# A change to a kernel

A Trainium2 kernel in raw Bass. Each change is traced through the code before it is run; then its result is given, and at the end why.

## The inputs

From the reference program:

~~~python
D_MODEL = 1024
BATCH = 1
SEQ = 2048
DEPTH = 1
DEC_BATCH = 8
DEC_SEQ = 16
PAST_LEN = 256
CHUNK = 64
CONV_WIDTH = 4
RMS_EPS = 1e-6
MIX_WIDTH = D_MODEL
LRU_WIDTH = MIX_WIDTH // 4
LRU_BLOCKS = 4
LRU_BLOCK = LRU_WIDTH // LRU_BLOCKS
LRU_C = 8.0
SSD_INNER = MIX_WIDTH // 4
SSD_HEAD_DIM = 64
SSD_HEADS = SSD_INNER // SSD_HEAD_DIM
SSD_GROUPS = 2
SSD_STATE = 128
SSD_CONV_DIM = SSD_INNER + 2 * SSD_GROUPS * SSD_STATE
GDN_WIDTH = MIX_WIDTH // 4
GDN_HEAD_DIM = 64
GDN_HEADS = GDN_WIDTH // GDN_HEAD_DIM
GDN_CONV_DIM = 3 * GDN_WIDTH
S5_WIDTH = MIX_WIDTH - LRU_WIDTH - SSD_INNER - GDN_WIDTH
S5_GROUP_CH = 16
S5_GROUPS = S5_WIDTH // S5_GROUP_CH
S5_STATE = 64
MEM_TOKENS = 256
MEM_HEADS = 4
MEM_HEAD_DIM = D_MODEL // MEM_HEADS
FFN_HIDDEN = ((8 * D_MODEL + 3 * 256 - 1) // (3 * 256)) * 256
IN_SIZES = (LRU_WIDTH, LRU_WIDTH, SSD_INNER, SSD_CONV_DIM, SSD_HEADS,
            GDN_CONV_DIM, GDN_WIDTH, GDN_HEADS, GDN_HEADS, S5_WIDTH)
IN_COLS = sum(IN_SIZES)
~~~

The reference program's inputs, by name, type and shape:

~~~text
x_prompt: float32 [1, 2048, 1024]
x_sample: float32 [8, 16, 1024]
mem_prompt: float32 [1, 256, 1024]
state_lru_h: float32 [1, 8, 256]
cache_lru_conv: float32 [1, 8, 3, 256]
state_ssd: float32 [1, 8, 4, 64, 128]
cache_ssd_conv: float32 [1, 8, 3, 768]
state_gdn: float32 [1, 8, 4, 64, 64]
cache_gdn_conv: float32 [1, 8, 3, 768]
state_s5_re: float32 [1, 8, 16, 64]
state_s5_im: float32 [1, 8, 16, 64]
cache_mem_k: float32 [1, 8, 256, 4, 256]
cache_mem_v: float32 [1, 8, 256, 4, 256]
norm_mix_g: float32 [1, 1024]
w_in: float32 [1, 1024, 2828]
w_out: float32 [1, 1024, 1024]
lru_conv_w: float32 [1, 4, 256]
lru_conv_b: float32 [1, 256]
lru_w_r: float32 [1, 4, 64, 64]
lru_b_r: float32 [1, 256]
lru_w_i: float32 [1, 4, 64, 64]
lru_b_i: float32 [1, 256]
lru_lambda: float32 [1, 256]
ssd_conv_w: float32 [1, 4, 768]
ssd_conv_b: float32 [1, 768]
ssd_dt_bias: float32 [1, 4]
ssd_a_log: float32 [1, 4]
ssd_d: float32 [1, 4]
ssd_norm_g: float32 [1, 256]
gdn_conv_w: float32 [1, 4, 768]
gdn_dt_bias: float32 [1, 4]
gdn_a_log: float32 [1, 4]
gdn_norm_g: float32 [1, 64]
s5_a_re: float32 [1, 16, 64]
s5_a_im: float32 [1, 16, 64]
s5_log_dt: float32 [1, 16]
s5_b_re: float32 [1, 16, 64, 16]
s5_b_im: float32 [1, 16, 64, 16]
s5_c_re: float32 [1, 16, 16, 64]
s5_c_im: float32 [1, 16, 16, 64]
s5_d: float32 [1, 256]
s5_w_glu: float32 [1, 256, 256]
s5_b_glu: float32 [1, 256]
norm_mem_g: float32 [1, 1024]
norm_cross_g: float32 [1, 1024]
w_cq: float32 [1, 1024, 1024]
w_ck: float32 [1, 1024, 1024]
w_cv: float32 [1, 1024, 1024]
w_co: float32 [1, 1024, 1024]
norm_ffn_g: float32 [1, 1024]
w_ffn_gate: float32 [1, 1024, 2816]
w_ffn_up: float32 [1, 1024, 2816]
w_ffn_down: float32 [1, 2816, 1024]
norm_final_g: float32 [1024]
~~~

## The kernel

This version passes the check below. Parts that the changes do not touch are left out, as marked.

~~~python
from contextlib import ExitStack
from dataclasses import dataclass, field
import numpy as np
import concourse.bass as bass
from concourse import mybir
F32 = mybir.dt.float32
F32R = mybir.dt.float32r
ACT = mybir.ActivationFunctionType
ALU = mybir.AluOpType
AX_X = mybir.AxisListType.X
P = 128
D = 1024
KD = D // P
PROMPT, SEQS, SEQ_LEN = 2048, 8, 16
TOKENS = PROMPT + SEQS * SEQ_LEN
TILES = TOKENS // P
PASSES = ((0, 2), (2, 5), (5, 8), (8, 11), (11, 14), (14, 17))
NP = len(PASSES)
CMAX = 3 * P
SL = SEQ_LEN + 3
# ... lines 21 to 24 left out
BLOCKS = (4, 4, 4, 4, 3, 3)
EPS = 1e-6
HALF = 1024
# ... lines 28 to 34 stand in the diff
TOP, TOP_S = 6, 3
def table(parts):
    out, n = {}, 0
    for name, width in parts:
        out[name] = (n, width)
        n += width
    return out, n
MIX, MIX_COLS = table([("U", P), ("L", P), ("strict", P), ("ident", P), ("levels", 7 * P), ("ct", 512), ("glu", 512),
                       ("w_r", 256), ("w_i", 256), ("ssd_d", 256)])
SMIX, SMIX_COLS = table([("Us", P), ("Ls", P), ("stricts", P), ("seqsel", SEQS)])
# ... lines 45 to 55 left out
WK = WZ1 + 2
WFS = WK + 16
WFV = WFS + 8
WO = WFV + 8
# ... lines 60 to 65 left out
def cols(p):
    return (PASSES[p][1] - PASSES[p][0]) * P
# ... lines 68 to 72 left out
class Sec:
    kind: str
    p: int = 0
    a: int = 0
    b: int = 0
    src: tuple = ()
    nf: int = 0
    w: int = -1
    f: int = 0
    hi: int = -1
    ni: int = -1
# ... lines 84 to 90 stand in the diff
    cv: int = -1
    g: int = -1
    gfree: tuple = ()
    gneed: tuple = ()
@dataclass
class Prep:
    kind: str
    p: int
    k: int
    hi: int
    ni: int
# ... lines 102 to 108 stand in the diff
        hs.append((kind, p))
        return len(hs) - 1
    def new_norm(kind, p):
        ns.append((kind, p))
        return len(ns) - 1
    def preps(kind, p, hi, ni=-1):
        return [Prep(kind, p, k, hi, ni) for k in range(KD)]
    def spread(secs, items):
        n = len(items) // len(secs)
        for i, s in enumerate(secs):
            s.preps += items[i * n:(i + 1) * n]
# ... lines 120 to 124 left out
                out.append(Sec("st", p, cols(p), tiles(p), nf=1, ni=ni))
# ... lines 126 to 139 left out
    def stage_b(p, hy):
        out = [Sec("w", p, d, 0, (("w", WO + d),), 1, hi=hy) for d in range(KD)]
        hc, ni = new_h("C", p), new_norm("C", p)
        for s in out:
            s.squares = [(ni, s.a)]
        out[-1].preps = preps("C", p, hc)
        n = prompt_at(p)[1]
        def score(h):
# ... lines 148 to 150 left out
            first = [Sec("s", p, h, 0, src, 1, hi=hc, ni=ni), Sec("st", p, P if p == 0 else 0, tiles(p), nf=1, ni=ni)]
# ... lines 152 to 169 left out
        spread(out[-4:], preps("F", p, hf, nf))
        t = 0
        last = []
# ... lines 173 to 183 left out
    secs = [Sec("begin")]
    begun = []
    h, n = new_h("A", 0), new_norm("A", 0)
    spread(secs, preps("A", 0, h, n))
    a = stage_a(0, h, n)
    windows = [("setup", len(secs), len(secs) + len(a) - 2)]
    secs += a
    h, n = new_h("M", 0), new_norm("M", 0)
    spread(secs[-1:], preps("M", 0, h, n))
    first = len(secs)
    kv = stage_kv(h, n)
# ... lines 195 to 227 stand in the diff
        f += s.nf
        s.w = secs[i - 2].w if s.kind == "s" and not s.src else w
        uses += s.src
# ... lines 231 to 237 left out
        squares = []
        for ni, k in s.squares:
            squares.append((ni, k, sq if k else -1, n))
# ... lines 241 to 259 stand in the diff
        elif s.kind == "g":
            s.ev, gev = gev, gev + 1
        elif s.kind == "z":
            s.q, q = q, q + s.nf
        elif s.kind in ("fs", "fv"):
            s.q, q = q, q + 2
        if s.kind == "u" and s.a < N_CONV:
            s.cv, cv = cv, cv + 1
        if s.kind in ("ss", "sv"):
# ... lines 269 to 276 left out
        taken = {"fs": [s.a % 2 * 2, s.a % 2 * 2 + 1], "fv": [s.a % 2 * 2, s.a % 2 * 2 + 1], "vo": range(4),
                 "so": range(4), "d": range(BLOCKS[s.a]) if s.kind == "d" else ()}.get(s.kind, ())
# ... lines 279 to 281 left out
        s.after = w
    return secs, hs, ns, uses, w_fill, fills_of_h, windows
SECS, HS, NS, USES, W_FILL, H_FILLS, WINDOWS = schedule()
N_W = len(USES)
ST_FILL = {s.ni: s.f for s in SECS if s.kind == "st"}
# ... lines 287 to 298 stand in the diff
SS_FILL = {s.a: s.f for s in SECS if s.kind == "ss"}
SP_FILL = {s.a: s.f for s in SECS if s.kind == "sp"}
SV_FILL = {s.a: s.f for s in SECS if s.kind == "sv"}
def stored(q, slot):
    return 16 * ((q + 1 - slot) // 2)
def spread_over_windows():
    plan = [0] * len(SECS)
    for name, first, end in WINDOWS:
        n = N_SETUP if name == "setup" else sections_of_mixer(name)
        at = [i for i in range(first + 2, end) if may_follow(i)]
# ... lines 309 to 316 left out
def dense_columns(i):
# ... lines 318 to 320 left out
    return {"u": KD * n, "w": KD * n, "g": KD * n, "up": KD * n, "k": KD * MEM, "sq": KD * P, "z": 2 * KD * n,
            "s": 2 * KD * P * s.nf, "vo": 8 * prompt, "so": 8 * P, "d": 2 * len(s.gneed) * n, "fs": 2048, "fv": 2048,
            "ss": 2048, "sv": 2048}.get(s.kind, 0)
def may_follow(i):
    s = SECS[i]
    return not (s.kind == "w" and s.a == KD - 1 or i + 1 < len(SECS) and SECS[i + 1].kind == "st")
CHUNK_SECTIONS, SAMPLE_SECTIONS, SCALAR_SECTIONS, N_SETUP = 21, 25, 4, 16
def sections_of_mixer(p):
# ... lines 329 to 334 stand in the diff
S_COUNT, P_COUNT, _n = {}, {}, 0
for _s in SECS:
    if _s.kind == "s":
        S_COUNT[_s.p, _s.a, _s.b] = _n
        _n += _s.nf
        P_COUNT[_s.p, _s.a] = _n
def three(eng, out, xh, xl, yh, yl, first, last):
    eng.matmul(out, xh, yh, start=first, stop=False)
    eng.matmul(out, xl, yh, start=False, stop=False)
    return eng.matmul(out, xh, yl, start=False, stop=last)
def v3(ap, a):
    return ap.rearrange("p (a b) -> p a b", a=a)
def per_head(ap, n, width=64):
# ... lines 348 to 351 left out
def evicted_at(i):
    s = SECS[i]
    if s.kind in ("u", "k", "g"):
        after = SECS[i + 1]
        return None if after.kind == "st" and after.ni == s.ni else s
    before = SECS[i - 1]
# ... lines 358 to 360 left out
def scores_at(i):
# ... lines 362 to 364 left out
    before = SECS[i - 1]
# ... lines 366 to 368 left out
for _i, _s in enumerate(SECS):
    STORED.append(_i + 1 if _s.kind in TWO_TILES else max(STORED[-1] if STORED else 0, _i - 1))
def program(nc, t):
    ctx = ExitStack()
    with ctx:
        names = iter(range(10000))
        def sb(stack, name, shape, dt=F32):
            return stack.enter_context(nc.sbuf_tensor(f"{name}_sb{next(names)}", shape, dt))
        def sem(name):
            return ctx.enter_context(nc.semaphore(name))
# ... lines 379 to 385 left out
        raw = [sb(ctx, f"raw{s}", [P, HALF_Z]) for s in range(RAWS)]
        whi = [sb(ctx, f"whi{s}", [P, HALF_Z], F32R) for s in range(SPLITS)]
        wlo = [sb(ctx, f"wlo{s}", [P, HALF_Z], F32R) for s in range(SPLITS)]
# ... lines 389 to 392 left out
        acc = sb(ctx, "acc", [P, 2, CMAX])
# ... lines 394 to 436 left out
        for name, width in dict(
                in_q=768, in_x=768, in_l=768, in_z=512, tqk=512, sqk=512, tv=256, kb=256, qd=256, wk=256, kd=256,
                cht=1024, lg=512, dec=512, decs=512, ST1=512, n8=16, tx=512, xdt=256, xw=256, dcs=512, yo=256, ys=256,
                ytm=512, th=512, la=256, lt=256, lb=256, p1=512, p2=512, p3=512, p4=512, s5y=256).items():
# ... lines 441 to 443 left out
        smix = sb(ctx, "smix", [P, SMIX_COLS])
# ... lines 445 to 451 left out
        def mc(name, j=0, n=None):
            o, width = MIX[name]
            return mixc[:, o + j:o + j + (width if n is None else n)]
        def sc(name, j=0, n=None):
            o, width = SMIX[name]
            return smix[:, o + j:o + j + (width if n is None else n)]
        ident = mc("ident")
        uc_dram = nc.dram_tensor("uc_dram", [P, U_TILES, TOKENS], F32, kind="Internal").ap()
# ... lines 460 to 475 stand in the diff
        uc_ready = sem("uc_ready")
        uc_stored = [sem(f"uc_stored{s}") for s in range(2)]
        g_hi_done, g_lo_done = sem("g_hi_done"), sem("g_lo_done")
        s_max, s_exp, p_done = sem("s_max"), sem("s_exp"), sem("p_done")
        gs_done, up_done = sem("gs_done"), sem("up_done")
        out_ready, out_stored = sem("out_ready"), sem("out_stored")
        qs_done, ps_done, pst_done = sem("qs_done"), sem("ps_done"), sem("pst_done")
        ps_max, ps_exp = sem("ps_max"), sem("ps_exp")
        kv_loaded = [sem(f"kv_loaded{s}") for s in range(KVS)]
        kv_used = sem("kv_used")
        par_loaded, const_loaded = sem("par_loaded"), sem("const_loaded")
        begun, tail_loaded = sem("begun"), sem("tail_loaded")
        sample_in, sample_stored, finals_stored = sem("sample_in"), sem("sample_stored"), sem("finals_stored")
# ... lines 489 to 492 left out
            return ld_flat[:, 0:512].rearrange("p (a b) -> p a b", a=4)
        def bank_in(eng, f):
            eng.wait_ge(full, f + 1)
# ... lines 496 to 507 stand in the diff
            bank = pe_bank(eng, s.f)
            for k in range(KD):
                if FIRST_OF_H[i]:
                    eng.wait_ge(hl_done, KD * s.hi + k + 1)
                last = three(eng, bank[:, 0:n], hi[:, k, :], lo[:, k, :], hh[:, k, 0:n], hl[:, k, 0:n],
                             k == 0, k == KD - 1)
                if H_LAST[s.hi] == i and k < KD - 1:
                    last.then_inc(h_used, 1)
            last.then_inc(full, 1)
        def pe_tokens(eng, i, s, c0, js, width):
            for j in js:
                bank = pe_bank(eng, s.f + j - js[0])
                at = slice(c0 + j * P, c0 + j * P + P)
# ... lines 521 to 527 stand in the diff
                    last = three(eng, bank[:, 0:width], hh[:, k, at], hl[:, k, at], hi, lo, k == 0, k == KD - 1)
                    if H_LAST[s.hi] == i and j == js[-1] and k < KD - 1:
                        last.then_inc(h_used, 1)
                last.then_inc(full, 1)
        def score_tiles(s):
            return range(s.b, s.b + s.nf)
        def pe_rows(eng, s, n):
# ... lines 535 to 537 left out
            for dd in range(2):
                bank = pe_bank(eng, s.f + dd)
                for k in range(kb):
                    if dd == 0 and s.b == 0:
                        eng.wait_ge(g_lo_done, s.gneed[k])
                    at = slice(dd * P, dd * P + P)
                    last = three(eng, bank[:, 0:n], hi[:, k, at], lo[:, k, at], g_hi[:, k, 0:n], g_lo[:, k, 0:n],
                                 k == 0, k == kb - 1)
                last.then_inc(full, 1)
        def pe_fold_scores(eng, s):
            hi, lo = (v3(w, 2) for w in pe_weights(eng, s))
            eng.wait_ge(g_lo_done, s.gneed[1])
            for j in range(2):
                bank = pe_bank(eng, s.f + j)
                for dd in range(2):
                    at = slice((2 * j + dd) * P, (2 * j + dd + 1) * P)
# ... lines 554 to 557 left out
                last.then_inc(full, 1)
        def pe_fold_values(eng, s):
            hi, lo = (v3(w, 2) for w in pe_weights(eng, s))
            eng.wait_ge(g_lo_done, s.gneed[1])
            for mt in range(2):
                bank = pe_bank(eng, s.f + mt)
                for e in range(2):
                    k = s.a % 2 * 2 + e
                    last = three(eng, bank[:, 0:512], g_hi[:, k, mt * P:mt * P + P], g_lo[:, k, mt * P:mt * P + P],
                                 hi[:, e, :], lo[:, e, :], e == 0, e == 1)
# ... lines 568 to 577 stand in the diff
                last = eng.matmul(bank[:, 0:n], ones[:], a[:, 0:n], start=True, stop=True)
            for j in range(cols_):
                last = eng.matmul(bank[:, n + j:n + j + 1], a[:, j * P:j * P + P], ones[:, 0:1], start=True, stop=True)
            last.then_inc(full, 1)
        def pe_turn_p(eng, s):
            n = prompt_at(s.p)[1]
            eng.wait_ge(p_done, P_COUNT[s.p, s.a])
            for mt in range(2):
# ... lines 586 to 588 left out
                last.then_inc(full, 1)
        def pe_sample_scores(eng, s):
            eng.wait_ge(qs_done, 2 * s.a + 2)
            bank = pe_bank(eng, s.f)
            for j in range(SEQS):
# ... lines 594 to 600 left out
                if j == SEQS - 1:
                    last.then_inc(full, 1)
# ... lines 603 to 605 left out
        def pe_sample_turn(eng, s):
# ... lines 607 to 612 left out
            last.then_inc(full, 1)
        def pe_sample_values(eng, s):
# ... lines 615 to 617 left out
            for j in range(SEQS):
# ... lines 619 to 626 left out
                if j == SEQS - 1:
                    last.then_inc(full, 1)
# ... lines 629 to 631 left out
        def pe_section(eng, i):
# ... lines 633 to 654 left out
            elif s.kind == "st":
# ... lines 656 to 661 left out
                pe_sample_turn(eng, s)
            elif s.kind == "sv":
# ... lines 664 to 674 stand in the diff
                    eng.wait_ge(full, ST_FILL[ni - 2] + 1)
                eng.activation(acc[:, ni % 2, 0:width], src, ACT.Square).then_inc(sq_done, 1)
            else:
                if sq >= 2:
                    eng.wait_ge(sq_used, sq - 1)
                eng.activation(sqb[:, sq % 2, 0:width], src, ACT.Square).then_inc(sq_done, 1)
        def h_gain(kind, k):
            return 1.0 if kind == "Y" else pcol({"A": "g_mix", "M": "g_mem", "C": "g_cross", "F": "g_ffn"}[kind], k)
        def h_cols(item):
            return MEM if item.kind == "M" else cols(item.p)
        def h_source(item):
# ... lines 686 to 697 stand in the diff
                eng.wait_ge(full, H_FILLS[item.hi - 1])
            eng.activation(hh[:, item.k, 0:n], src, ACT.Copy, scale=h_gain(item.kind, item.k)).then_inc(hh_done, 1)
# ... lines 700 to 703 left out
        def act_unit(eng, s):
            eng.wait_ge(g_scaled if s.kind == "g" else ev_done, s.ev + 1)
            if s.kind == "g":
                out = gs[:, s.a % 2, 0:cols(s.p)]
                eng.activation(out, out, ACT.Silu).then_inc(g_gated, 1)
                return
            if s.kind == "k":
                eng.wait_ge(full, s.gfree[0])
                eng.activation(g_hi[:, s.a % 4, 0:MEM], uc[:, s.q % 2, 0:MEM], ACT.Copy).then_inc(g_hi_done, 1)
# ... lines 713 to 731 left out
        def act_second(eng, i):
            s = evicted_at(i) if i >= 0 else None
            if s is not None and s.cv >= 0:
                out = uc[:, s.q % 2, 0:cols(s.p)]
                eng.wait_ge(conv_done, s.cv + 1)
# ... lines 737 to 740 left out
        def act_exp(eng, s):
            if s.a < 2:
                end = Q_END[min(s.p + 1, NP - 1)]
                eng.wait_ge(uc_stored[0], stored(end, 0))
                eng.wait_ge(uc_stored[1], stored(end, 1))
            else:
                eng.wait_ge(full, PT_FILL[s.p, s.a - 2] + 2)
            first = score_tiles(s)[0]
            for j in score_tiles(s):
                o, at, bank = s.a % 2 * 3 + j, prompt_at(s.p)[0] // P + j, (s.f + j - first) % 3
                eng.wait_ge(s_max, S_COUNT[s.p, s.a, s.b] + j - first + 1)
# ... lines 752 to 755 left out
        def act_section(eng, i):
            s = SECS[i]
            before = SECS[i - 1].after if i else 0
# ... lines 759 to 773 left out
            if s.kind == "z":
                for j in range(tiles(s.p)):
# ... lines 776 to 779 left out
                    at = cols(s.p) + j
                    eng.activation(out[:, 0:256], bank[:, 0:256], ACT.Silu,
                                   scale=rstd[:, s.ni % 2, at:at + 1]).then_inc(uc_ready, 1)
                    eng.drain().then_inc(free[(s.f + j) % 3], 1)
            elif s.kind in ("fs", "fv"):
                eng.wait_ge(g_lo_done, sum(o.kind == "k" for o in SECS[:i]))
                for j in range(2):
                    out = act_slot(eng, s.q + j)
                    bank = bank_in(eng, s.f + j)
                    eng.activation(out, bank, ACT.Copy).then_inc(uc_ready, 1)
                    eng.drain().then_inc(free[(s.f + j) % 3], 1)
            elif s.kind == "pt":
                wide = prompt_at(s.p)[1] * P
                for mt in range(2):
                    bank = bank_in(eng, s.f + mt)
                    eng.wait_ge(full, s.gfree[mt])
                    eng.activation(g_hi[:, s.a % 2 * 2 + mt, 0:wide], bank[:, 0:wide], ACT.Copy).then_inc(g_hi_done, 1)
            elif s.kind == "ss":
                eng.wait_ge(ps_max, s.a + 1)
                if s.a:
                    eng.wait_ge(full, SP_FILL[s.a - 1] + 1)
# ... lines 801 to 805 left out
            elif s.kind == "sp":
                bank = bank_in(eng, s.f)
                if s.a:
                    eng.wait_ge(full, SV_FILL[s.a - 1] + 1)
                eng.activation(pr[:, 4:6, :].rearrange("p a b -> p (a b)"), bank, ACT.Copy).then_inc(pst_done, 1)
                eng.drain().then_inc(free[s.f % 3], 1)
            elif s.kind == "sv":
                bank = bank_in(eng, s.f)
                for e in range(2):
                    eng.wait_ge(full, s.gfree[e])
                    eng.activation(g_hi[:, s.a % 2 * 2 + e, 0:P], bank[:, e * P:e * P + P],
                                   ACT.Copy).then_inc(g_hi_done, 1)
            elif s.kind == "up":
                eng.wait_ge(up_done, HID * s.p + s.a + 1)
                eng.wait_ge(full, s.gfree[0])
                eng.activation(g_hi[:, s.a - sum(BLOCKS[:s.b]), 0:n], gf[:, s.a % 2, 0:n], ACT.Copy).then_inc(g_hi_done, 1)
# ... lines 822 to 834 stand in the diff
                eng.wait_ge(sq_done, count + 1)
                eng.drain()
                a = acc[:, ni % 2, 0:width]
                eng.tensor_tensor(a, a, sqb[:, sq % 2, 0:width], ALU.add).then_inc(sq_used, 1)
        def dve_low(eng, item):
            n, src = h_cols(item), h_source(item)
            low, high = hl[:, item.k, 0:n], hh[:, item.k, 0:n].bitcast(F32)
            eng.wait_ge(hh_done, KD * item.hi + item.k + 1)
            if item.kind == "Y":
                eng.tensor_tensor(low, src, high, ALU.subtract).then_inc(hl_done, 1)
            else:
                eng.scalar_tensor_tensor(low, src, h_gain(item.kind, item.k), high, ALU.mult,
                                         ALU.subtract).then_inc(hl_done, 1)
        def dve_preps(eng, items):
# ... lines 849 to 863 stand in the diff
            scale = rstd[:, s.ni % 2]
            if s.kind == "g":
                eng.tensor_tensor(gs[:, s.a % 2, 0:n], bank[:, 0:n], scale[:, 0:n], ALU.mult).then_inc(g_scaled, 1)
# ... lines 867 to 884 left out
            up = u[:, SEQS * SL:SEQS * SL + 3 + P]
# ... lines 886 to 893 left out
        def dve_taps(eng, s):
            eng.wait_ge(tap_done, s.cv + 1)
            n = cols(s.p)
            u, out = ust[:, s.q % 2], uc[:, s.q % 2]
            for tap in (1, 2, 3):
                wc = pcol("conv_w", tap * N_CONV + s.a)
                if s.p == 0:
                    us = u[:, 0:SEQS * SL].rearrange("p (s c) -> p s c", s=SEQS)
                    o = SEQS * SL + tap
                    so = v3(out[:, 0:P], SEQS)
# ... lines 904 to 960 left out
        def dve_section(eng, i):
            s = SECS[i]
            before = SECS[i - 1].after if i else 0
# ... lines 964 to 977 left out
            if s.kind == "z" and s.a == 0:
                for j in range(tiles(s.p)):
                    bank = bank_in(eng, s.f + j)
                    at = n + j
                    eng.tensor_scalar(raw12[:, s.p % 2, j, :], bank[:, 256:256 + N_SMALL],
                                      rstd[:, s.ni % 2, at:at + 1], None, ALU.mult).then_inc(r12_done, 1)
            elif s.kind == "w":
# ... lines 985 to 988 left out
                eng.tensor_tensor(x[:, s.a, 0:n], x[:, s.a, 0:n], bank[:, 0:n], ALU.add).then_inc(x_done, 1)
                eng.drain().then_inc(free[s.f % 3], 1)
            elif scores_at(i) is not None:
                s = scores_at(i)
                for j in score_tiles(s):
# ... lines 994 to 997 left out
                    at = prompt_at(s.p)[0] // P + j
                    eng.scalar_tensor_tensor(soft[:, o, 1:2], soft[:, o, 0:1], -1.0, score_c[:, at:at + 1], ALU.mult,
                                             ALU.mult).then_inc(s_max, 1)
            elif s.kind in ("vo", "so", "d"):
                c0, wide = {"vo": (prompt_at(s.p)[0], prompt_at(s.p)[1] * P), "so": (0, P), "d": (0, n)}[s.kind]
                for dd in range(2):
# ... lines 1004 to 1010 stand in the diff
                    eng.wait_ge(full, SS_FILL[s.a - 2] + 1)
                elif s.b == 0:
# ... lines 1013 to 1023 left out
            elif s.kind == "up":
                eng.wait_ge(gs_done, HID * s.p + s.a + 1)
                bank = bank_in(eng, s.f)
# ... lines 1027 to 1067 stand in the diff
                elif src[0] == "w_z0":
                    ap = t["w_z0"][src[1]]
                elif src[0] == "ws":
# ... lines 1071 to 1088 stand in the diff
                else:
                    if item.k == 0:
                        for out in ("y_l", "y_x", "y_s", "y_g"):
                            eng.wait_ge(ms[out], 16 * PASSES[item.p][1])
                    src = y_dram[:, item.k, t0:t0 + n]
                eng.dma_start(ldb[:, item.ld % LDS, 0:n], src).then_inc(ld_loaded[item.ld % LDS], 16)
        def sp_stores(eng, i):
            s = evicted_at(i) or SECS[i]
            t0, n = PASSES[s.p][0] * P, cols(s.p)
# ... lines 1098 to 1125 left out
        def sp_x(eng, p):
            if p:
                eng.wait_ge(out_stored, 16 * KD * p)
# ... lines 1129 to 1132 left out
        def after_mixer(s):
            return bool(s.preps) and s.preps[0].kind == "Y"
        def sp_section(eng, i):
            s = SECS[i]
            before = SECS[i - 1].after if i else 0
            if i == 0:
                sp_weights(eng, 0, RAWS)
                sp_tiles(eng, s.preps)
# ... lines 1141 to 1146 stand in the diff
                sp_stores(eng, i)
            if i:
                sp_tiles(eng, s.preps[LDS:])
# ... lines 1150 to 1156 stand in the diff
                    sp_x(eng, s.p)
                if s.p == 0:
                    eng.wait_ge(uc_stored[0], stored(Q_KV, 0))
                    eng.wait_ge(uc_stored[1], stored(Q_KV, 1))
            elif s.kind in ("ss", "sv"):
                for j in range(SEQS):
                    k = s.kv + j
                    if k >= KVS:
                        eng.wait_ge(kv_used, k - KVS + 1)
                    elif k == 2:
                        eng.wait_ge(hl_done, KD * HS.index(("Y", 0)) + KD)
# ... lines 1168 to 1174 stand in the diff
            turn=2, bu=2, dec_g=1, ch=2, dec_s=1, kq=1, gates=1, turnx=1, score=1, st_t=1, xl=(6, 3), yl=(6, 3),
            ssdy=1, ssdst=(1, 0), s5o=2, glu=1, uw=1, ws=1, ob=1, gst=(1, 0), ytr=2, yt=(0, 1), share=(0, 1), stp=(0, 4),
            tqk=3, nr=1, dec_x=2, txs=1, chs=2, th=1, la=1, yo=1, yos=(0, 1), lsq=1, sts=1, uws=1, rs=1, gsq=1, grs=1,
# ... lines 1178 to 1182 left out
        ms = {k: sem("m_" + k) for k in list(per_chunk) + ["in_q", "in_x", "in_l", "in_z", "y_l", "y_x", "y_s", "y_g"]}
        tok_pe, tok_act, tok_dve, tok_exp = sem("tok_pe"), sem("tok_act"), sem("tok_dve"), sem("tok_exp")
        setup_act, setup_dve, setup_pe = sem("setup_act"), sem("setup_dve"), sem("setup_pe")
        state_done = sem("state_done")
        class Chunk:
# ... lines 1188 to 1198 left out
            def before(self, name):
# ... lines 1200 to 1210 left out
        def head(name, h, width=64):
# ... lines 1212 to 1251 left out
        def pe_chunk(eng, k):
# ... lines 1253 to 1320 left out
            if k.sample:
                for g in range(2):
                    for s in range(SEQS):
                        o = 256 + g * P + s * SEQ_LEN
                        at = slice(s * SEQ_LEN, (s + 1) * SEQ_LEN)
# ... lines 1326 to 1378 left out
            if k.sample:
                for s in range(SEQS):
                    for src in range(2):
                        for h in range(4):
                            r = slice(h % 2 * 64, h % 2 * 64 + 64)
                            at = slice(h // 2 * P + s * SEQ_LEN, h // 2 * P + (s + 1) * SEQ_LEN)
# ... lines 1385 to 1483 left out
        def act_chunk(eng, k):
            k.need("turn", 1)
            eng.activation(m["tqk"], banks[:, 3, :], ACT.Copy).then_inc(ms["tqk"], 1)
            eng.activation(m["sqk"], banks[:, 3, :], ACT.Square).then_inc(ms["tqk"], 1)
            k.need("turn", 2)
            eng.activation(m["tv"], banks[:, 4, 0:256], ACT.Copy).then_inc(ms["tqk"], 1)
# ... lines 1490 to 1495 left out
            for b in range(2):
                k.need("ch", b + 1)
                eng.activation(cht[:, 4 * b:4 * b + 4, :].rearrange("p a t -> p (a t)"), banks[:, 3 + b, :],
                               ACT.Copy).then_inc(ms["chs"], 1)
# ... lines 1500 to 1519 left out
            eng.activation(m["ST1"], banks[:, 3, :], ACT.Copy).then_inc(ms["sts"], 1)
            yield
            k.need("turnx")
            eng.activation(m["tx"], banks[:, 4, :], ACT.Copy).then_inc(ms["txs"], 1)
# ... lines 1524 to 1529 left out
            if k.sample:
                eng.activation(m["yo"], banks[:, 7, 256:512], ACT.Copy).then_inc(ms["yos"], 1)
# ... lines 1532 to 1703 left out
        def dve_bu(eng, k, j, bank_a, bank_b):
            k.need("bu", j + 1)
            for dst, src, part in (("p1", 0, 0), ("p2", 1, 1), ("p3", 1, 0), ("p4", 0, 1)):
                at = slice(src * 256, src * 256 + 256)
# ... lines 1708 to 1718 left out
        def dve_scan(eng, k, j):
# ... lines 1720 to 1723 left out
            if k.sample:
# ... lines 1725 to 1731 left out
                for part, src in enumerate((p1, p3)):
                    first = v4(k, src[:])[:, :, :, 0]
# ... lines 1734 to 1774 left out
        def gdn_state(eng, state, j, r, total, bank):
            for half in range(2):
                at = slice(half * 64, half * 64 + 64)
# ... lines 1778 to 1800 left out
        def dve_chunk(eng, k):
# ... lines 1802 to 1869 left out
            for j in range(2):
                for s in range(k.seqs):
                    o = slice(j * P + s * k.len, j * P + (s + 1) * k.len)
                    first = lru_hs[:, j, s:s + 1] if k.sample else lru_h[:, j:j + 1]
# ... lines 1874 to 2294 left out
def blocks(w):
    k = w.shape[0] // P
    out = []
    for j in range(0, w.shape[1], HALF // 4 if k > 2 else HALF // 2):
        part = w[:, j:j + (HALF // 4 if k > 2 else HALF // 2)].reshape(k, P, -1).transpose(1, 0, 2).reshape(P, -1)
        out.append(np.concatenate([part, np.zeros((P, HALF - part.shape[1]), np.float32)], axis=1))
    return out
def lay_out(a):
# ... lines 2303 to 2324 left out
    at = 0
# ... lines 2326 to 2347 left out
    for i, part in enumerate(("re", "im")):
# ... lines 2349 to 2379 left out
    for part, name in enumerate(("s5_b_re", "s5_b_im")):
# ... lines 2381 to 2393 left out
OUTPUTS = dict(y_t=[P, KD, TOKENS], p_mem_kt=[D, MEM], p_mem_vt=[D, MEM], p_ssd=[P, 256], p_gdn=[P, 256],
# ... lines 2395 to 2413 left out
def kernel(**inputs):
# ... lines 2415 to 2419 left out
    t.update((name, nc.dram_tensor(name, shape, F32, kind="ExternalOutput").ap()) for name, shape in OUTPUTS.items())
# ... lines 2421 to 2423 left out
~~~

## The check

Each version is built for the chip and then run in the instruction-level simulator with its race detector on. The run must end, and the outputs must be finite and agree with the reference within bounds. A version can fail by a data race, a semaphore race, a deadlock, NaN or inf, wrong values, a read of memory that it has not written, or a refusal by the build. The simulator fills memory that was never written with NaN and refuses most reads of bytes that still belong to an earlier tile.

## Change 1, to the kernel above

~~~diff
--- before.py
+++ after.py
@@ -28,7 +28,7 @@
 N_SMALL = 12
 HALF_Z = HALF + 4 * N_SMALL
 RAWS, SPLITS, LDS, KVS = 3, 4, 3, 3
-SPLIT_AHEAD, LOAD_AHEAD = 2, 4
+SPLIT_AHEAD, LOAD_AHEAD, KEPT_AHEAD = 2, 4, 2
 N_CONV, GATE, DU, U_TILES = 14, 14, 16, 18
 U_ORDER = tuple(range(8, 14)) + tuple(range(2, 8)) + (0, 1, 14, 15, 16, 17)
 LEVELS = (1, 2, 4, 8, 16, 32, 64)
@@ -84,7 +84,6 @@
     q: int = -1
     preps: list = field(default_factory=list)
     squares: list = field(default_factory=list)
-    sums: list = field(default_factory=list)
     after: int = 0
     kv: int = -1
     ev: int = -1
@@ -102,7 +101,6 @@
     ld: int = -1
     sq: int = -1
     n: int = -1
-    pn: int = -1
 def schedule():
     hs, ns = [], []
     def new_h(kind, p):
@@ -195,33 +193,45 @@
     h, n = new_h("A", 1), new_norm("A", 1)
     spread(kv[-4:], preps("A", 1, h, n))
     secs += kv + stage_a(1, h, n)
-    windows.append((0, first, len(secs) - 1))
+    windows.append((0, first, len(secs) - 2))
     for p in range(NP):
         hy = new_h("Y", p)
         if p < NP - 1:
             spread(secs[-1:], preps("Y", p, hy))
         else:
-            spread(secs[-4:], preps("Y", p, hy))
+            spread([s for s in secs if s.kind == "d"][-4:], preps("Y", p, hy))
         first = len(secs)
         b = stage_b(p, hy)
         secs += b
         last = [secs[-4 + i] for i in range(4)]
         if p + 2 < NP:
             h, n = new_h("A", p + 2), new_norm("A", p + 2)
-            spread(last, preps("A", p + 2, h, n))
+            ups = [s for s in b if s.kind == "up"]
+            spread(ups[8:8 + KD], preps("Q", p + 2, -1, n))
+            spread(last, preps("A", p + 2, h))
             a = stage_a(p + 2, h, n)
         else:
             a = []
         fin = new_norm("final", p)
-        for s in last:
-            s.sums = [(fin, 2 * s.b), (fin, 2 * s.b + 1)]
         st = Sec("st", p, cols(p), 0, nf=1, ni=fin)
-        end = Sec("final", p)
-        a = a[:5] + [st, end] + a[5:] if a else [st, end]
+        end = [Sec("final", p, k) for k in range(0, KD, 2)]
+        if a:
+            units = [s for s in a if s.kind == "u"]
+            for k in range(KD):
+                units[1 + k].squares = [(fin, k)]
+            at = a.index(units[9]) + 1
+            a[at:at] = [st]
+            for e, u in zip(end, units[10:]):
+                at = a.index(u) + 1
+                a[at:at] = [e]
+        else:
+            for s in last:
+                s.squares = [(fin, 2 * s.b), (fin, 2 * s.b + 1)]
+            a = [st] + end
         secs += a
         if p + 1 < NP:
-            windows.append((p + 1, first, len(secs) - (1 if p + 2 < NP else 8)))
-    w = f = ld = sq = n = q = kvn = ev = cv = g = pn = gev = 0
+            windows.append((p + 1, first, len(secs) - (2 if p + 2 < NP else 11)))
+    w = f = ld = sq = n = q = kvn = ev = cv = g = gev = 0
     uses, w_fill, fills_of_h, slot_fill, slot_tile = [], [], {}, {}, {}
     for i, s in enumerate(secs):
         s.f = f
@@ -241,19 +251,12 @@
             sq, n = sq + (k > 0), n + 1
         s.squares = squares
         for x in s.preps:
-            if x.kind in "AMY":
+            if x.kind in "AMYQ":
                 x.ld, ld = ld, ld + 1
-            if x.kind == "A" and x.p >= 2:
-                x.pn, pn = pn, pn + 1
-            elif x.kind in "AM":
+            if x.kind in "AMQ" and x.ni >= 0:
                 x.n, n = n, n + 1
                 if x.k:
                     x.sq, sq = sq, sq + 1
-        sums = []
-        for ni, k in s.sums:
-            sums.append((ni, k, pn))
-            pn += 1
-        s.sums = sums
         if s.kind in ("u", "k"):
             s.q, q = q, q + 1
             s.ev, ev = ev, ev + 1
@@ -287,12 +290,10 @@
 LD_PREP = {x.ld: x for s in SECS for x in s.preps if x.ld >= 0}
 N_LD = len(LD_PREP)
 H_LAST = {s.hi: i for i, s in enumerate(SECS) if s.hi >= 0}
-SQ_COUNT, SUM_COUNT = {}, {}
+SQ_COUNT = {}
 for _s in SECS:
     SQ_COUNT.update((ni, sq + 1) for ni, k, sq, n in _s.squares if k)
     SQ_COUNT.update((x.ni, x.sq + 1) for x in _s.preps if x.sq >= 0)
-    SUM_COUNT.update((ni, pn + 1) for ni, k, pn in _s.sums)
-    SUM_COUNT.update((x.ni, x.pn + 1) for x in _s.preps if x.pn >= 0)
 Q_END = [max(s.q + s.nf for s in SECS if s.kind == "z" and s.p == p) for p in range(NP)]
 Q_KV = max(s.q + 2 for s in SECS if s.kind in ("fs", "fv"))
 PT_FILL = {(s.p, s.a): s.f for s in SECS if s.kind == "pt"}
@@ -329,6 +330,21 @@
     n = tiles(p) * CHUNK_SECTIONS + SCALAR_SECTIONS
     return n + SAMPLE_SECTIONS - CHUNK_SECTIONS if p == 0 else n
 PLAN = spread_over_windows()
+def is_kept(src):
+    if src[0] == "w":
+        return src[1] < WK or WO <= src[1] < WO + KD
+    return True
+W_SPLIT, W_KEPT, W_LOAD, KEPT = [], [], [], {}
+for _src in USES:
+    _first = _src not in KEPT
+    if _first and is_kept(_src):
+        KEPT[_src] = len(KEPT)
+    W_SPLIT.append(sum(n >= 0 for n in W_SPLIT) if _first else -1)
+    W_KEPT.append(KEPT[_src] if _first and is_kept(_src) else -1)
+    W_LOAD.append(-1 if _first else KEPT[_src])
+def in_slot(table, n):
+    return sum(table[k] >= 0 for k in range(n % SPLITS, n + 1, SPLITS))
+W_KEPT_USE = {k: n for n, k in enumerate(W_KEPT) if k >= 0}
 W_WIDTH = [HALF_Z if src[0] == "w_z0" else HALF for src in USES]
 LD_LOADS = {n: n // LDS + 1 for n in range(N_LD)}
 R12_COUNT = [first for first, _ in PASSES]
@@ -460,16 +476,19 @@
         z_dram = nc.dram_tensor("z_dram", [TOKENS, 512], F32, kind="Internal").ap()
         y_dram = nc.dram_tensor("y_dram", [P, KD, TOKENS], F32, kind="Internal").ap()
         ws_dram = nc.dram_tensor("ws_dram", [HEADS, 2, P, HALF], F32, kind="Internal").ap()
+        kept_dram = nc.dram_tensor("kept_dram", [len(KEPT), 2, P, HALF_Z], F32R, kind="Internal").ap()
         vo_dram = nc.dram_tensor("vo_dram", [2, 4, P, 4, 256], F32, kind="Internal").ap()
         full = sem("bank_full")
         free = [sem(f"bank_free{b}") for b in range(3)]
         raw_loaded = [sem(f"raw_loaded{s}") for s in range(RAWS)]
         w_hi_done, w_lo_done = sem("w_hi_done"), sem("w_lo_done")
+        w_kept = [sem(f"w_kept{s}") for s in range(SPLITS)]
+        w_loaded = [sem(f"w_loaded{s}") for s in range(SPLITS)]
         ld_loaded = [sem(f"ld_loaded{s}") for s in range(LDS)]
         sq_done, sq_used = sem("sq_done"), sem("sq_used")
         rms_done, rstd_done = sem("rms_done"), sem("rstd_done")
         hh_done, hl_done, h_used = sem("hh_done"), sem("hl_done"), sem("h_used")
-        sum_done, g_scaled, g_gated = sem("sum_done"), sem("g_scaled"), sem("g_gated")
+        g_scaled, g_gated = sem("g_scaled"), sem("g_gated")
         x_loaded, x_done = sem("x_loaded"), sem("x_done")
         ev_done, tap_done, conv_done = sem("unit_evicted"), sem("tap_done"), sem("conv_done")
         r12_done = sem("r12_done")
@@ -496,12 +515,22 @@
             return banks[:, f % 3]
         def x_count(p, stage, d):
             return 24 * p + 8 * stage + d + 1
+        def weights_in(eng, n):
+            if W_LOAD[n] >= 0:
+                eng.wait_ge(w_loaded[n % SPLITS], 32 * in_slot(W_LOAD, n))
+            else:
+                eng.wait_ge(w_lo_done, W_SPLIT[n] + 1)
+        def slot_free(eng, n):
+            if n >= SPLITS:
+                eng.wait_ge(full, W_FILL[n - SPLITS])
+                if W_KEPT[n - SPLITS] >= 0:
+                    eng.wait_ge(w_kept[n % SPLITS], 32 * in_slot(W_KEPT, n - SPLITS))
         def pe_bank(eng, f):
             if f >= 3:
                 eng.wait_ge(free[f % 3], f // 3)
             return banks[:, f % 3]
         def pe_weights(eng, s):
-            eng.wait_ge(w_lo_done, s.w + 1)
+            weights_in(eng, s.w)
             return whi[s.w % SPLITS][:, 0:HALF], wlo[s.w % SPLITS][:, 0:HALF]
         def pe_columns(eng, i, s, n):
             hi, lo = (v3(w, KD) for w in pe_weights(eng, s))
@@ -521,7 +550,7 @@
                 for k in range(KD):
                     n = s.w + k // 4
                     if k % 4 == 0:
-                        eng.wait_ge(w_lo_done, n + 1)
+                        weights_in(eng, n)
                     if FIRST_OF_H[i] and j == js[0]:
                         eng.wait_ge(hl_done, KD * s.hi + k + 1)
                     hi, lo = (w[n % SPLITS][:, k % 4 * width:k % 4 * width + width] for w in (whi, wlo))
@@ -568,10 +597,7 @@
                 last.then_inc(full, 1)
         def pe_stats(eng, s):
             n, cols_ = s.a, s.b
-            if s.ni in SUM_COUNT:
-                eng.wait_ge(sum_done, SUM_COUNT[s.ni])
-            else:
-                eng.wait_ge(sq_used, SQ_COUNT[s.ni])
+            eng.wait_ge(sq_used, SQ_COUNT[s.ni])
             bank = pe_bank(eng, s.f)
             a = acc[:, s.ni % 2]
             if n:
@@ -664,11 +690,13 @@
                 pe_sample_values(eng, s)
         def act_splits(eng, now, upto):
             for n in range(now, upto):
-                eng.wait_ge(raw_loaded[n % RAWS], 16 * (n // RAWS + 1))
-                if n >= SPLITS:
-                    eng.wait_ge(full, W_FILL[n - SPLITS])
+                m = W_SPLIT[n]
+                if m < 0:
+                    continue
+                eng.wait_ge(raw_loaded[m % RAWS], 16 * (m // RAWS + 1))
+                slot_free(eng, n)
                 width = W_WIDTH[n]
-                eng.activation(whi[n % SPLITS][:, 0:width], raw[n % RAWS][:, 0:width], ACT.Copy).then_inc(w_hi_done, 1)
+                eng.activation(whi[n % SPLITS][:, 0:width], raw[m % RAWS][:, 0:width], ACT.Copy).then_inc(w_hi_done, 1)
         def act_square(eng, src, ni, k, sq, width):
             if k == 0:
                 if ni >= 2:
@@ -686,12 +714,14 @@
             return (x[:, item.k] if item.kind in "CF" else ldb[:, item.ld % LDS])[:, 0:h_cols(item)]
         def act_prep(eng, item):
             n, src = h_cols(item), h_source(item)
-            if item.kind in "AMY":
+            if item.kind in "AMYQ":
                 eng.wait_ge(ld_loaded[item.ld % LDS], 16 * LD_LOADS[item.ld])
             else:
                 eng.wait_ge(x_done, x_count(item.p, 0 if item.kind == "C" else 1, item.k))
             if item.n >= 0:
                 act_square(eng, src, item.ni, item.k, item.sq, n)
+            if item.kind == "Q":
+                return
             if item.hi and item.k < KD - 1:
                 eng.wait_ge(h_used, (KD - 1) * (item.hi - 1) + item.k + 1)
             elif item.hi:
@@ -822,13 +852,17 @@
             for item in s.preps:
                 act_prep(eng, item)
             for ni, k, sq, count in s.squares:
-                eng.wait_ge(x_done, x_count(s.p, 0 if s.kind == "w" else 1, k))
-                act_square(eng, x[:, k, 0:n], ni, k, sq, n)
+                kind, p = NS[ni]
+                eng.wait_ge(x_done, x_count(p, ("C", "F", "final").index(kind), k))
+                act_square(eng, x[:, k, 0:cols(p)], ni, k, sq, cols(p))
         def dve_splits(eng, now, upto):
             for n in range(now, upto):
-                eng.wait_ge(w_hi_done, n + 1)
+                m = W_SPLIT[n]
+                if m < 0:
+                    continue
+                eng.wait_ge(w_hi_done, m + 1)
                 width = W_WIDTH[n]
-                eng.tensor_tensor(wlo[n % SPLITS][:, 0:width], raw[n % RAWS][:, 0:width],
+                eng.tensor_tensor(wlo[n % SPLITS][:, 0:width], raw[m % RAWS][:, 0:width],
                                   whi[n % SPLITS][:, 0:width].bitcast(F32), ALU.subtract).then_inc(w_lo_done, 1)
         def dve_square(eng, ni, k, sq, count, width):
             if k:
@@ -849,15 +883,16 @@
             for item in items:
                 if item.n >= 0:
                     dve_square(eng, item.ni, item.k, item.sq, item.n, h_cols(item))
-                dve_low(eng, item)
+                if item.kind != "Q":
+                    dve_low(eng, item)
         def dve_norm_tail(eng, s):
             dve_preps(eng, [item for item in s.preps if item not in before_adds(s)])
             for ni, k, sq, count in s.squares:
-                dve_square(eng, ni, k, sq, count, cols(s.p))
+                dve_square(eng, ni, k, sq, count, cols(NS[ni][1]))
         def before_adds(s):
             return s.preps[:-1] if s.kind == "w" else []
         def at_once(s):
-            return s.kind == "st" or s.kind == "w" and s.a == KD - 1 or bool(s.squares) and s.b == 3
+            return s.kind == "st" or s.kind == "w" and s.a == KD - 1 or s.kind in ("vo", "so", "d") and bool(s.squares) and s.b == 3
         def dve_unit(eng, s):
             n = cols(s.p)
             bank = bank_in(eng, s.f)
@@ -1004,7 +1039,7 @@
                     bank = bank_in(eng, s.f + dd)
                     out = x[:, 2 * s.b + dd, c0:c0 + wide]
                     eng.tensor_tensor(out, out, bank[:, 0:wide], ALU.add).then_inc(free[(s.f + dd) % 3], 1)
-                    if s.squares or s.sums:
+                    if s.kind != "d" or s.a == len(BLOCKS) - 1:
                         eng.drain().then_inc(x_done, 1)
             elif s.kind == "sq":
                 if s.a >= 2:
@@ -1027,41 +1062,37 @@
                 eng.tensor_tensor(gf[:, s.a % 2, 0:n], gs[:, s.a % 2, 0:n], bank[:, 0:n], ALU.mult).then_inc(up_done, 1)
                 eng.drain().then_inc(free[s.f % 3], 1)
             elif s.kind == "final":
-                ni = SECS[i - 1].ni
-                for k in range(KD):
+                ni = NS.index(("final", s.p))
+                for k in (s.a, s.a + 1):
                     eng.scalar_tensor_tensor(x[:, k, 0:n], x[:, k, 0:n], pcol("g_final", k), rstd[:, ni % 2, 0:n],
                                              ALU.mult, ALU.mult).then_inc(out_ready, 1)
             if at_once(SECS[i]):
                 dve_norm_tail(eng, SECS[i])
-        def pool_sum(eng, src, ni, k, width):
-            a = acc[:, ni % 2, 0:width]
-            if k == 0:
-                eng.wait_ge(full, ST_FILL[ni - 2] + 1)
-                eng.tensor_tensor(a, src, src, ALU.mult)
-            else:
-                sq = smix[:, 0:width]
-                eng.tensor_tensor(sq, src, src, ALU.mult)
-                eng.drain()
-                eng.tensor_tensor(a, a, sq, ALU.add)
-            eng.drain().then_inc(sum_done, 1)
         def pool_section(eng, i):
             unit = evicted_at(i)
             if unit is not None and unit.kind == "g":
                 g = gs[:, unit.a % 2, 0:cols(unit.p)]
                 eng.wait_ge(g_gated, unit.ev + 1)
                 eng.tensor_tensor(g, g, rstd[:, unit.ni % 2, 0:cols(unit.p)], ALU.mult).then_inc(gs_done, 1)
-            s = SECS[i]
-            for item in s.preps:
-                if item.pn >= 0:
-                    eng.wait_ge(ld_loaded[item.ld % LDS], 16 * LD_LOADS[item.ld])
-                    pool_sum(eng, h_source(item), item.ni, item.k, h_cols(item))
-            for ni, k, pn in s.sums:
-                eng.wait_ge(x_done, x_count(s.p, 2, k))
-                pool_sum(eng, x[:, k, 0:cols(s.p)], ni, k, cols(s.p))
+        def sp_kept(eng, n):
+            slot_free(eng, n)
+            first = W_KEPT_USE[W_LOAD[n]]
+            eng.wait_ge(w_kept[first % SPLITS], 32 * in_slot(W_KEPT, first))
+            for part, w in enumerate((whi, wlo)):
+                eng.dma_start(w[n % SPLITS][:, 0:W_WIDTH[n]],
+                              kept_dram[W_LOAD[n], part, :, 0:W_WIDTH[n]]).then_inc(w_loaded[n % SPLITS], 16)
+        def sp_keep(eng, n):
+            eng.wait_ge(w_lo_done, W_SPLIT[n] + 1)
+            for part, w in enumerate((whi, wlo)):
+                eng.dma_start(kept_dram[W_KEPT[n], part, :, 0:W_WIDTH[n]],
+                              w[n % SPLITS][:, 0:W_WIDTH[n]]).then_inc(w_kept[n % SPLITS], 16)
         def sp_weights(eng, now, upto):
             for n in range(now, upto):
-                if n >= RAWS:
-                    eng.wait_ge(w_lo_done, n - RAWS + 1)
+                m = W_SPLIT[n]
+                if m < 0:
+                    continue
+                if m >= RAWS:
+                    eng.wait_ge(w_lo_done, m - RAWS + 1)
                 src = USES[n]
                 if src[0] == "w":
                     ap = t["w"][src[1]]
@@ -1071,18 +1102,19 @@
                     ap = ws_dram[src[1], src[2]]
                 else:
                     ap = vo_dram[src[1], src[2]].rearrange("p k c -> p (k c)")
-                eng.dma_start(raw[n % RAWS][:, 0:W_WIDTH[n]], ap).then_inc(raw_loaded[n % RAWS], 16)
+                eng.dma_start(raw[m % RAWS][:, 0:W_WIDTH[n]], ap).then_inc(raw_loaded[m % RAWS], 16)
         def sp_tiles(eng, items):
             for item in items:
-                if item.kind not in "AMY":
+                if item.ld < 0:
                     continue
                 if item.ld >= LDS:
                     last = LD_PREP[item.ld - LDS]
-                    eng.wait_ge(hl_done, KD * last.hi + last.k + 1)
-                    if last.pn >= 0:
-                        eng.wait_ge(sum_done, last.pn + 1)
+                    if last.kind == "Q":
+                        eng.wait_ge(sq_done, last.n + 1)
+                    else:
+                        eng.wait_ge(hl_done, KD * last.hi + last.k + 1)
                 n, t0 = h_cols(item), PASSES[item.p][0] * P
-                if item.kind == "A":
+                if item.kind in "AQ":
                     src = t["x_t"][:, item.k, t0:t0 + n]
                 elif item.kind == "M":
                     src = t["mem_t"][:, item.k, :]
@@ -1141,6 +1173,12 @@
             elif after_mixer(s):
                 sp_tiles(eng, s.preps[:LDS])
             sp_weights(eng, min(N_W, before + LOAD_AHEAD) if i else RAWS, min(N_W, s.after + LOAD_AHEAD))
+            for n in range(min(N_W, before + KEPT_AHEAD) if i else 0, min(N_W, s.after + KEPT_AHEAD)):
+                if W_LOAD[n] >= 0:
+                    sp_kept(eng, n)
+            for n in range(before, s.after):
+                if W_KEPT[n] >= 0:
+                    sp_keep(eng, n)
             for j in range(STORED[i - 1] if i else 0, max(STORED[i - 1] if i else 0, i if s.kind in TWO_TILES else i - 1)):
                 sp_stores(eng, j)
             if s.kind in TWO_TILES:
@@ -1150,7 +1188,7 @@
             if i + 1 < len(SECS) and not after_mixer(SECS[i + 1]):
                 sp_tiles(eng, SECS[i + 1].preps[:LDS])
             n, t0 = cols(s.p), PASSES[s.p][0] * P
-            if s.kind == "z" and s.a == 0 and s.p >= 2:
+            if s.kind == "u" and s.b == 16 and s.p >= 2:
                 sp_x(eng, s.p - 1)
             elif s.kind == "w" and s.a == 0:
                 if s.p in (0, NP - 1):
@@ -1168,7 +1206,7 @@
                     src = t["k_cache_t" if s.kind == "ss" else "v_cache"][s.a, j]
                     eng.dma_start(kv_slot(k), v3(src, 4)).then_inc(kv_loaded[k % KVS], 16)
             elif s.kind == "final":
-                for k in range(KD):
+                for k in (s.a, s.a + 1):
                     eng.wait_ge(out_ready, KD * s.p + k + 1)
                     eng.dma_start(t["y_t"][:, k, t0:t0 + n], x[:, k, 0:n]).then_inc(out_stored, 16)
         per_chunk = dict(
~~~

### Trace

1. Hunks in diff order.
 - Constants: KEPT_AHEAD=2. Sec.sums and Prep.pn removed.
 - schedule(): Y preps of the last pass go to the last four `d`; A norm squares become "Q" preps on `up` 8..15; final squares move to `u` units 1..8 of stage_a(p+2), the `st` goes after units[9], four `final` sections after units 10..13; the windows after setup leave out more sections at the end (2 for 1, 11 for 8).
 - Numbering: Q gets ld, n and sq; sums lose theirs. SUM_COUNT removed.
 - W_SPLIT, W_KEPT, W_LOAD, KEPT, in_slot, W_KEPT_USE are new.
 - kept_dram (DRAM, F32R), semaphores w_kept[4] and w_loaded[4] are new; sum_done is removed.
 - weights_in and slot_free; pe_weights, pe_tokens, pe_stats use them or sq_used.
 - act_splits and dve_splits index raw by m; act_prep returns for Q; squares take their pass and stage from NS.
 - dve_preps, dve_norm_tail, at_once.
 - The x_done condition in `vo`/`so`/`d`.
 - `final` handles two columns per section; pool_sum removed.
 - sp_kept, sp_keep, sp_weights, sp_tiles, sp_section, the sp_x trigger, final stores.

2. Source tables. Is every non-first use present in KEPT? `_first = _src not in KEPT`: a source outside is_kept (WK..WO-1, or from WO+KD up) is never put in KEPT, so each of its uses is a split. A kept source goes in on its first use, and `W_LOAD` then reads `KEPT[_src]`. No KeyError. W_SPLIT numbers 0,1,2.. over splits only. Closed.

3. Raw ring. Split m is in raw[m%3], and SP waits `w_lo_done, m - RAWS + 1`. For m=3 that is 1, so split 0's subtraction is done, and it followed ACT's copy through w_hi_done. raw_loaded waits 16*(m//3+1), one load per slot in flight. Closed.

4. Kept store. sp_keep waits `w_lo_done, W_SPLIT[n] + 1`, which covers wlo, and whi through w_hi_done. Two DMAs add 16 each to w_kept[n%4]. Can use n+4 overwrite the slot first? `slot_free(eng, n)` waits `32*in_slot(W_KEPT, n-SPLITS)` when n-4 was kept. For n=4 with use 0 kept that is 32, the full count of both copies, and the next keep of that slot follows the split that waited for it. The Trainium skill's DMA page says only the full count means landed; here no second pair is in flight on the semaphore. Closed.

5. Kept load. It waits slot_free and the first use's w_kept, then adds 32 to w_loaded[n%4]. PE waits `32*in_slot(W_LOAD, n)`. The slot's next load waits full at W_FILL[n], after PE's wait. Source and destination are both F32R, so HWDGE needs no cast. Closed.

6. Does SP wait for itself? In one section the order is raw loads to after+4, kept loads to after+2, then keeps of [before, after). The furthest raw load, use after+3, waits for a split at or before use after, which needs the keep of use after-4. The printed consumers use at most two weights per section (pe_tokens: `n = s.w + k // 4`, k<8), so after-4 < before and that keep was issued in an earlier section. A kept load of n<after+2 needs full for a use below after-2, at most in the section before. No cycle is seen in the printed lines. The src lists of some sections are left out.

7. Q preps. ldb reuse: `if last.kind == "Q": wait_ge(sq_done, last.n + 1)`. The only reader of a Q tile is act_square, which increments sq_done in n order. A preps without ni have n=-1 and only scale and subtract; hl_done covers them. Closed.

8. acc slots. Norm numbers: A0=0, M=1, A1=2, C0=3, F0=4, A2=5, final0=6, C1=7. A2 (slot 1) starts at `up` 8 and waits for `ST_FILL[ni - 2]`, C0's sums. final0 (slot 0) waits for F0's sums. C1 waits for A2's. Closed. The finals sit after units 10..13 and the x reload for the next pass is triggered by `u` with b == 16; how b is set for units is left out.

9. x_done. The wait value is `24 * p + 8 * stage + d + 1`: a pass must produce exactly 8 for `w`, 8 for attention output, 8 for the FFN. The old condition was `if s.squares or s.sums`. The new one is `if s.kind != "d" or s.a == len(BLOCKS) - 1`. For `d`, the last group has four sections of two, giving 8. For `vo` and `so`, every section now increments. How many are there? vo_dram is `[2, 4, P, 4, 256]`: four column blocks of 256 make the 1024 columns, and one block contracts four tiles of 128 = 512 rows. Four heads times 256 memory tokens are 1024 rows, so two groups are needed. `pt` writes `g_hi[:, s.a % 2 * 2 + mt]`, two heads filling four slots, which agrees, and `vo` takes range(4). Each group walks b=0..3 with x column `2*s.b + dd`, so it alone gives 8 increments, and two groups give 16. The sample `so` sections in pass 0 add more.

10. Could only the last group matter? Each section does `eng.tensor_tensor(out, out, bank..., ALU.add)` on x, so x column 0 is final only after the last group's b=0. Its squares go with the last four sections, as `at_once` (squares and b == 3) and `spread(out[-4:], preps("F", p, hf, nf))` show.

11. Values for pass 0. After the eight `w` sections x_done=8. If a `vo` section comes first, its b=0 brings it to 10; the same holds for `so`. By the end of any first group it is 16. ACT's F square for k=0 waits x_count(0,1,0)=9, and for k=7 it waits 16. All eight thresholds are met by the first group. In the last group DVE still waits for `full`, then rewrites x[:, 0]; ACT's `activation(sqb or acc, x[:, k])` needs nothing from that addition. ACT reads x[:, 0] while DVE may be adding into it: nothing printed orders the two. The F prep, `wait_ge(x_done, x_count(item.p, 1, item.k))`, reads x just as early.

12. Does a later wait on ACT's path close it? Besides x_done, Act squares and preps take sq_used, h_used and `full` at older fills, which concern acc, sqb and hh. sq_used shows that DVE has added sqb into acc before ACT overwrites sqb; it does not order ACT's read of x after DVE's add in the last group. Left-out lines of the act section could hold bank waits, yet `full` for a fill says nothing of DVE's add of that same fill. The excess also carries on: pass 0 ends with at least 32 increments, so pass 1's C waits from 25 up are partly met before pass 1 begins, and the `final` squares are early too.

13. Ranking. The x_done surplus is structural and holds on every schedule: F normalization in pass 0 reads x unordered with DVE's writes. The race detector should meet it before values are compared. Wrong values are the second outcome, a hang is unlikely since the waits are only met too soon. The kept-weight traffic closed. Forecast: a data race on x between ACT reads and DVE additions.

Verdict before the run: it fails with a data race (chance of passing: 8 in 100).

### Result

The version was refused by the build.

~~~text
ValueError: only gpsimd can initiate dmas that cast (dtypes that differ, or float32r to float32r), but attempted to cast in_=AP(tensor=SBTensorHandle(name='whi0_sb9', shape=VecI64([128, 1072]), dtype=dt.float32r, base_partition=0, manual_sbuf_range=None, manual_base_name=None, donated_from=None), offset=0, ap=[[1072, 128], [1, 1024]], const_val=None, runtime_checks=(), dep_tracking_offset=None) to out=AP(tensor=DRamTensorHandle(name='kept_dram', shape=VecI64([46, 2, 128, 1072]), dtype=dt.float32r, base_partition=0, manual_sbuf_range=None, manual_base_name=None, donated_from=None), offset=0, ap=[[1072, 128], [1, 1024]], const_val=None, runtime_checks=(), dep_tracking_offset=None)
  line 2313, in _: weave(sp, sp_section, sp_mixer)
  line 2274, in weave: section(eng, i)
  line 1181, in sp_section: sp_keep(eng, n)
  line 1087, in sp_keep: eng.dma_start(kept_dram[W_KEPT[n], part, :, 0:W_WIDTH[n]],
~~~

## Trying a fix

The build refuses the store in `sp_keep`: `whi0_sb9` and `kept_dram` are both float32r, and the message counts float32r to float32r as a cast, which only gpsimd may initiate. SP issues it through `eng.dma_start`. The change's `kept_dram` line declares F32R, and `sp_keep` and `sp_kept` pass F32R slices. A repair can name both ends F32, so that SP copies the bits unchanged; moving the copies to gpsimd would also move their waits and order. The load in `sp_kept` has the same slip and is mended too. Behind it stands the fault of step 9: the new x_done condition counts every `vo` and `so` section, while `x_count` allows eight for that stage. `s.squares` restores the old choice there, and the last `d` group keeps its own clause.

~~~diff
--- before.py
+++ after.py
@@ -477,5 +477,5 @@
         y_dram = nc.dram_tensor("y_dram", [P, KD, TOKENS], F32, kind="Internal").ap()
         ws_dram = nc.dram_tensor("ws_dram", [HEADS, 2, P, HALF], F32, kind="Internal").ap()
-        kept_dram = nc.dram_tensor("kept_dram", [len(KEPT), 2, P, HALF_Z], F32R, kind="Internal").ap()
+        kept_dram = nc.dram_tensor("kept_dram", [len(KEPT), 2, P, HALF_Z], F32, kind="Internal").ap()
         vo_dram = nc.dram_tensor("vo_dram", [2, 4, P, 4, 256], F32, kind="Internal").ap()
         full = sem("bank_full")
@@ -1040,5 +1040,5 @@
                     out = x[:, 2 * s.b + dd, c0:c0 + wide]
                     eng.tensor_tensor(out, out, bank[:, 0:wide], ALU.add).then_inc(free[(s.f + dd) % 3], 1)
-                    if s.kind != "d" or s.a == len(BLOCKS) - 1:
+                    if s.squares or s.kind == "d" and s.a == len(BLOCKS) - 1:
                         eng.drain().then_inc(x_done, 1)
             elif s.kind == "sq":
@@ -1080,5 +1080,5 @@
             eng.wait_ge(w_kept[first % SPLITS], 32 * in_slot(W_KEPT, first))
             for part, w in enumerate((whi, wlo)):
-                eng.dma_start(w[n % SPLITS][:, 0:W_WIDTH[n]],
+                eng.dma_start(w[n % SPLITS][:, 0:W_WIDTH[n]].bitcast(F32),
                               kept_dram[W_LOAD[n], part, :, 0:W_WIDTH[n]]).then_inc(w_loaded[n % SPLITS], 16)
         def sp_keep(eng, n):
@@ -1086,5 +1086,5 @@
             for part, w in enumerate((whi, wlo)):
                 eng.dma_start(kept_dram[W_KEPT[n], part, :, 0:W_WIDTH[n]],
-                              w[n % SPLITS][:, 0:W_WIDTH[n]]).then_inc(w_kept[n % SPLITS], 16)
+                              w[n % SPLITS][:, 0:W_WIDTH[n]].bitcast(F32)).then_inc(w_kept[n % SPLITS], 16)
         def sp_weights(eng, now, upto):
             for n in range(now, upto):
~~~

With F32 on both sides neither DMA casts, and the stored bits are the already rounded halves. The kernel already reads `whi` through `.bitcast(F32)`, but writing a matmul operand through such a view is new, and the build may object. The x_done count returns to eight per stage. The left-out lines, such as how `b` is set for the units that trigger `sp_x`, may hide another race, so a pass is only somewhat likelier than a failure. Chance of passing: 60 in 100.

The patched version passed the check.

The run confirms that the build accepts the float32 views on both DMAs and that the check passes; the patched version was not run on a chip. The patch cures the refusal and keeps the stored weights. No run tested the `x_done` hunk alone, so the race it removes is likely but not proven. That `s.squares` holds for just the last group of `vo` and `so` rests on left-out lines.

## Why change 1 failed

The deciding rule is in the message, and the Trainium skill's DMA page gives the reason: a float32r source is read as float32, so a float32r destination always casts, and a cast during DMA needs GpSimd. Before the change the printed weight DMA filled `raw`, an F32 tensor; ACT and DVE wrote `whi` and `wlo`, so no printed weight DMA touched float32r.

On a chip. The build refuses this version, so no program exists and nothing reaches a chip.

The trace in hindsight. Step 5 went wrong: "Source and destination are both F32R, so HWDGE needs no cast." It took equal dtypes for a plain copy. Step 4 looked only at semaphores for the store, and step 13 repeated that the weight traffic closed.

The race in steps 9 to 12 was not reached by the run of change 1. It is likely as read, and the patched version drops the condition that would cause it. Even so, a refusal by the build comes before any race can be detected, so it had to rank first. Step 12 also understates its own number: with at least 8 + 16 + 8 = 32 increments, all eight C waits of pass 1, 25 to 32, are met early, not partly.

To carry over. When a change adds a DMA from SP or ACT that touches a float32r tensor, check the dtypes of both sides: a float32r destination counts as a cast even from a float32r source, and so do dtypes that differ, so both sides need one dtype other than float32r, such as float32 (as in the repair), or the DMA must be issued from GpSimd.
